# A change to a kernel

A Trainium2 kernel in raw Bass. Each change is traced through the code before it is run; then its result is given, and at the end why.

## The inputs

From the reference program:

~~~python
D_MODEL = 1024
BATCH = 1
SEQ = 512
DEPTH = 2
ATT_HEADS = 8
ATT_KV_HEADS = 2
HEAD_DIM = 64
IDX_HEADS = 8
IDX_DIM = 64
TOPK_MAX = 256
Q_BLOCK = 128
ROPE_THETA = 10000.0
RWKV_HEADS = 4
RWKV_HEAD = 64
RWKV_DECAY_LORA = 32
RWKV_A_LORA = 32
RWKV_MV_LORA = 32
RWKV_GATE_LORA = 64
RWKV_GN_EPS = 64e-5
GDN_HEADS = 4
GDN_HEAD = 64
GDN_CONV = 4
GDN_CHUNK = 64
D_FF = 2816
NORM_EPS = 1e-6
ATT_W = ATT_HEADS * HEAD_DIM
KV_W = ATT_KV_HEADS * HEAD_DIM
RWKV_W = RWKV_HEADS * RWKV_HEAD
GDN_W = GDN_HEADS * GDN_HEAD
MIX_W = ATT_W + RWKV_W + GDN_W
ATT_SPLITS = (ATT_W, KV_W, KV_W, IDX_HEADS * IDX_DIM, IDX_DIM, IDX_HEADS)
RWKV_SPLITS = (RWKV_W, RWKV_W, RWKV_W, RWKV_DECAY_LORA, RWKV_A_LORA, RWKV_GATE_LORA)
GDN_SPLITS = (GDN_W, GDN_W, GDN_W, GDN_W, GDN_HEADS, GDN_HEADS)
RWKV_IN = sum(RWKV_SPLITS)
GROUP_SPLITS = (sum(ATT_SPLITS), RWKV_IN, sum(GDN_SPLITS))
IN_W = sum(GROUP_SPLITS)
GRID_W = 64
CTX_LEN = 256
N_EVEN = (DEPTH + 1) // 2
N_ODD = DEPTH // 2
def setup_inputs(seed=0):
    out = dict(first_inputs(seed))
    for name, value in second_inputs(seed + 1).items():
        if name != "x":
            out[name + "_2"] = value
    return out
def setup_inputs(seed=0):
    import zlib
    import numpy as np
    out = dict(_drawn_inputs(seed))
    spreads = {}
    factors = {'att_q_norm': 8.0,
     'att_k_norm': 8.0,
     'rwkv_a0': 3.08,
     'rwkv_gn_w': 5.625,
     'rwkv_gn_b': 5.206,
     'rwkv_v0': 8.0,
     'rwkv_v_down': 7.233,
     'rwkv_v_up': 7.099,
     'gdn_o_norm': 4.679,
     'ctx_2': 6.401,
     'ada_b_2': 2.751,
     'norm1_g_2': 2.783,
     'norm2_g_2': 4.311,
     'q_norm_g_2': 8.0,
     'kv_norm_g_2': 8.0,
     'q_gain_2': 8.0,
     'k_gain_2': 8.0}
    for name, (base, spread) in spreads.items():
        noise = np.random.default_rng([zlib.crc32(name.encode()), seed]).standard_normal(out[name].shape)
        drawn = base * np.exp(spread * noise) if base else spread * noise
        out[name] = __import__('jax').numpy.asarray(drawn.astype(out[name].dtype))
    for name, factor in factors.items():
        out[name] = (out[name] * factor).astype(out[name].dtype)
    return out
~~~

## The kernel

This version passes the check below. Parts that the changes do not touch are left out, as marked.

~~~python
from contextlib import ExitStack
import numpy as np
import concourse.bass as bass
from concourse import mybir
P = 128
T = 512
D = 1024
KD = D // P
FF = 2816
NF = FF // P
DEPTH = 2
TB = T // P
CTX = 256
TK = T + CTX
HD = 64
QKD = 96
NORM_EPS = 1e-6
RING = 4
FFN_ORDER = (7, 4, 5, 6, 0, 1, 2, 3)
TILE = 1024
# ... lines 21 to 28 left out
PHASES = []
for _layer in range(DEPTH):
    PHASES += [(f"ffn{2 * _layer}", 66), (f"att_in{_layer}", ATT_TILES), (f"rec_in{_layer}", REC_TILES),
               (f"mix_out{_layer}", KD), (f"ffn{2 * _layer + 1}", 66)]
PHASES += [("mla_in", 18), ("mla_q", 4), ("mla_kv", 3), ("mla_out", KD), ("ffn4", 66),
           ("dft_group", 1), ("dft_time", 4), ("fourier_out", KD), ("ffn5", 66)]
BASE = {}
N_TILES = 0
for _name, _n in PHASES:
# ... lines 38 to 43 stand in the diff
PARAMS = [("ffn_g", 6 * KD), ("mix_g", 4 * KD), ("ada_b", ADA_TILES)]
for _layer in range(DEPTH):
    PARAMS += [(f"mu{_layer}", 7)] + [(f"{n}{_layer}", 2) for n in ("w0", "a0", "k_k", "k_a", "r_k", "gn_w", "gn_b")]
# ... lines 47 to 51 left out
for _name, _n in PARAMS:
# ... lines 53 to 57 left out
CONSTS = [("ident", P), ("ones", P), ("ones_head", P), ("rot", P), ("cos", T), ("sin", T), ("strict", P), ("incl", P),
          ("causal_neg", P), ("decay_neg", P), ("sel_pair", 2 * P), ("sel_head", 4 * P), ("eps", 4), ("levels", N_LEVELS * P)]
CONSTS_2 = [("rot2", P), ("cos2", T), ("sin2", T)]
CONST_AT = {}
N_CONSTS = 0
for _name, _n in CONSTS:
# ... lines 64 to 67 left out
for _name, _n in CONSTS_2:
    CONST2_AT[_name] = N_CONSTS_2
    N_CONSTS_2 += _n
EPS_NORM, EPS_L2, EPS_GN, EPS_ONE = range(4)
GN_EPS = 64e-5
L2_EPS = 1e-12
NEG = -1e30
TAKEN = -3e38
TOPK = 128
ROW_WI, ROW_B, ROW_A = 0, 32, 64
# ... lines 78 to 85 stand in the diff
        S = {}
        def sem(*names):
            for name in names:
                S[name] = ctx.enter_context(nc.semaphore(name))
# ... lines 90 to 93 left out
        w_hi = sb("w_hi", [P, RING, TILE], F32R)
# ... lines 95 to 100 left out
        rtok_room = sb("rtok", [P, TB + 1])
        rtok, unused = rtok_room[:, 0:TB], rtok_room[:, TB:TB + 1]
        head_tok = sb("head_tok", [P, 96])
        ada = sb("ada", [P, 2, ADA_TILES])
        gmod = sb("gmod", [P, 2, KD])
# ... lines 106 to 112 left out
        with nc.sbuf_tensor("w_raw", [P, RING, TILE], F32) as w_raw:
            pass
        w_lo = sb("w_lo", [P, RING, TILE], F32R)
        with nc.sbuf_tensor("core_mem", [P, 16, T], F32) as core_mem:
# ... lines 117 to 123 left out
        with ExitStack() as mla_scope:
            def rounded(name, shape):
                return mla_scope.enter_context(nc.sbuf_tensor(name, shape, F32R))
# ... lines 127 to 130 left out
        with ExitStack() as fourier_scope:
            g_hi = fourier_scope.enter_context(nc.sbuf_tensor("g_hi", [P, 16, T], F32R))
            g_lo = fourier_scope.enter_context(nc.sbuf_tensor("g_lo", [P, 16, T], F32R))
        mem = sb("mem", [P, 48, T])
        ps = ctx.enter_context(nc.psum_tensor("ps", [P, 8, T], F32))
        def const(name, lo=0, n=P):
            return consts[:, CONST_AT[name] + lo:CONST_AT[name] + lo + n]
        def param(name, c=0, n=1):
            return params[:, PARAM_AT[name] + c:PARAM_AT[name] + c + n]
# ... lines 140 to 144 left out
        def eps(which):
            return const("eps", which, 1)
# ... lines 147 to 198 left out
        INDEX_PAIRS = [(n, c) for n in (3, 2, 1) for c in range(4)]
        FIRST_INDEX_TILE = 6
        def index_pair(tile):
# ... lines 202 to 208 stand in the diff
                return h_hi, h_lo
            return a_lo[:, 6:6 + KD, :], a_lo[:, 6 + KD:6 + 2 * KD, :]
        def raw_banks(name):
            return 4, 5
# ... lines 213 to 223 stand in the diff
        def probs_unit(i):
            return core_mem[:, S_P + i, :] if i < 2 else sq[:, i - 2, :]
        N_PAIRS = len(ITEMS) // 2
# ... lines 227 to 233 left out
        ctx_sq = flat2[:, 12 * T:12 * T + KD * CTX].rearrange("p (k t) -> p k t", k=KD)
# ... lines 235 to 238 left out
        consts2 = flat2[:, 4 * T:4 * T + N_CONSTS_2]
# ... lines 240 to 244 left out
        MLA_ORDER = (0, 1, 2, 6, 7, 8, 3, 4, 5, *range(9, 18))
        LATENT_BANKS = ((0, None), (1, None), (3, None), (4, 6), (5, 7), (4, 6))
        Q_UNITS, K_UNITS, V_UNITS = 8, KB, KB
# ... lines 248 to 284 left out
        def ada_col(layer, part, k, which=0):
            q = (6 * layer + part) * KD + k
            return ada[:, which, q:q + 1]
        def ada_cols(layer, part, which=0):
            q = (6 * layer + part) * KD
            return ada[:, which, q:q + KD]
        x_loaded = [ctx.enter_context(nc.semaphore(f"x_loaded{s}")) for s in range(2)]
        w_loaded = [ctx.enter_context(nc.semaphore(f"w_loaded{s}")) for s in range(RING)]
        ada_loaded = [ctx.enter_context(nc.semaphore(f"ada_loaded{s}")) for s in range(2)]
        sem("basics_loaded", "consts_loaded", "w_hi_ready", "w_lo_ready", "w_used", "out_stored")
        sem("sq_ready", "ss_ready", "std_ready", "rtok_ready", "rstd_ready", "hf_ready", "h_hi_ready", "h_ready", "x_ready")
        sem("sq_added", "raw_hi", "raw_lo", "raw_used", "raw_scaled", "raw_evened")
        sem("silu_ready", "af_ready", "a_hi_ready", "a_ready", "down_added")
        sem("cond_loaded", "cond_ready", "ada_used")
        sem("dve_order", "act_order")
        sem("ap_ready", "conv_act_v", "gates_moved", "beta_spread", "g_spread", "dt_spread")
        sem("proj_out", "rot_ready", "roped", "head_sq", "head_sum", "head_std", "head_inv", "head_spread", "head_done")
        sem("wi_ready", "v_ready", "v_out", "index_ready", "relu_ready", "score_added", "bonus_taken")
        sem("s_ready", "max_ready", "p_ready", "p_turned", "pt_out", "pv_done", "o_taken", "ot_ready", "y_att_out")
        sem("shifted", "lora_in", "lora_ready", "gates_ready", "decay_in", "decay_ready", "kk_in", "vf_moved", "vd_ready", "vd_out",
            "vu_ready", "v_gate", "bonus_in", "bonus_sum", "rwkv_ready", "turned", "turned_out")
        sem("conv_ready", "sp_in", "sp_ln", "g_ready", "beta_ready", "g_turned", "g_taken", "spread_taken", "eg_ready", "dt_ready",
            "kd_ready", "gdn_ready")
# ... lines 308 to 317 stand in the diff
            first, last = 2 * P, CONST_AT["eps"]
            half = KD // 2
            x_t = io["x_t"].rearrange("(k p) t -> p k t", p=P)
            sp.dma_start(x[:, 0:half, :], x_t[:, 0:half, :]).then_inc(x_loaded[0], 16)
            sp.dma_start(consts[:, 0:first], io["consts"][:, 0:first]).then_inc(S["basics_loaded"], 16)
            levels, merge = CONST_AT["levels"], CONST_AT["levels"] + SMALL_LEVEL * P
            sp.dma_start(consts[:, last:levels], io["consts"][:, last:levels]).then_inc(S["basics_loaded"], 16)
            sp.dma_start(params[:, :], io["params"]).then_inc(S["basics_loaded"], 16)
            sp.dma_start(x[:, half:, :], x_t[:, half:, :]).then_inc(x_loaded[1], 16)
            for s in range(RING):
                sp.dma_start(w_raw[:, s, :], io["tiles"][s]).then_inc(w_loaded[s], 16)
            sp.dma_start(consts[:, first:last], io["consts"][:, first:last]).then_inc(S["consts_loaded"], 16)
            sp.dma_start(consts[:, levels:], io["consts"][:, merge:merge + P]).then_inc(S["consts_loaded"], 16)
            sp.dma_start(lora[:, :, :], io["lora"].rearrange("l p n -> p l n")).then_inc(S["consts_loaded"], 16)
            sp.dma_start(v_down[:, :, :], io["v_down"].rearrange("(c p) n -> p c n", p=P)).then_inc(S["consts_loaded"], 16)
# ... lines 333 to 351 stand in the diff
                sp.wait_ge(S["gates_moved"], 32 * l + 16)
                sp.wait_ge(S["bonus_sum"], l + 1)
                for h in range(4):
                    sp.dma_start(core_mem[HD * (h % 2):HD * (h % 2) + HD, R_SQ + h // 2, :], gates[0, h].partition_broadcast(HD)).then_inc(S["beta_spread"], 16)
                sp.wait_ge(S["g_ready"], l + 1)
                sp.dma_start(gates[1], soft).then_inc(S["gates_moved"], 16)
                sp.wait_ge(S["gates_moved"], 32 * l + 32)
                sp.wait_ge(S["bonus_taken"], l + 1)
                for h in range(4):
                    sp.dma_start(sil[HD * (h % 2):HD * (h % 2) + HD, h // 2, :], gates[1, h].partition_broadcast(HD)).then_inc(S["g_spread"], 16)
                sp.wait_ge(S["conv_ready"], l + 1)
                for h in range(4):
                    sp.dma_start(mem[:, 20:24, blk(2 * (h % 2) + h // 2)], gates[1, h].rearrange("(n t) -> n t", t=P).partition_broadcast(P)).then_inc(S["dt_spread"], 16)
            start = RING
            for l in range(DEPTH):
                stop = BASE[f"mix_out{l}"] + RING
                load_tiles(start, stop)
                spread_gates(l)
                start = stop
# ... lines 371 to 388 stand in the diff
            def due(name, n=1):
                seen[name] = seen.get(name, 0) + n
                return seen[name]
            def link(ins):
                ins.then_inc(S["act_order"], 1)
                act.wait_ge(S["act_order"], due("act_order"))
            def round_tile(t, i=None, step=RING):
                if i is None and t >= stream_tiles:
                    return
                turn = t // RING + 1
                act.wait_ge(w_loaded[t % RING], 16 * turn if i is None else 16 * i + 16 * turn)
                nc.scalar.activation(w_hi[:, t % RING, :], w_raw[:, t % RING, :], ACT.Copy).then_inc(S["w_hi_ready"], 1)
            def square_x(n, k, updates):
                if updates:
                    act.wait_ge(S["x_ready"], KD * (updates - 1) + n + 1)
                else:
                    act.wait_ge(x_loaded[k // (KD // 2)], 16)
                norms = seen.get("norms", 0)
                if n == 0 and norms:
                    act.wait_ge(S["ss_ready"], norms)
                if n > len(squares):
                    act.wait_ge(S["sq_added"], (KD - 2) * norms + n - len(squares))
                nc.scalar.activation(square_slot(n), x[:, k, :], ACT.Square).then_inc(S["sq_ready"], 1)
# ... lines 412 to 415 left out
            def raise_raw(name, k):
                nc.scalar.activation(raw_parts(name)[0][:, k, :], x[:, k, :], ACT.Copy, scale=raw_gain(name, k)).then_inc(S["raw_hi"], 1)
            def norm_raw(name, updates):
                order, base = raw_order(name), BASE[name]
                early, todo = seen.pop("early"), order[seen.pop("raw_early"):]
# ... lines 421 to 425 left out
                nc.scalar.activation(rtok[:, :], ps[:, 7, 0:TB], ACT.Sqrt, scale=1.0 / D, bias=eps(EPS_NORM)).then_inc(S["std_ready"], 1)
                for t in seen.pop("late_tiles"):
# ... lines 428 to 444 left out
            def norm_x(order, updates, between=None, shift=None):
                for n in range(seen.pop("early", 0), KD):
                    square_x(n, order[n], updates)
                    if not updates and 3 <= n < 5:
                        round_tile(n - 3)
                if between:
                    between()
                act.wait_ge(S["ss_ready"], due("norms"))
                nc.scalar.activation(rtok[:, :], ps[:, 7, 0:TB], ACT.Sqrt, scale=1.0 / D, bias=eps(EPS_NORM)).then_inc(S["std_ready"], 1)
                for t in seen.pop("late_tiles"):
                    round_tile(t)
                round_h(range(KD), shift)
# ... lines 457 to 465 left out
                seen["late_tiles"] = [base + KD - 1 + 4]
            def round_h(chunks, shift=None):
                for n, k in enumerate(chunks):
                    act.wait_ge(S["hf_ready"], due("hf_ready"))
                    if shift is None:
                        ins = nc.scalar.activation(h_hi[:, k, :], sil[:, n % 2, :], ACT.Copy)
                    else:
                        ins = nc.scalar.activation(h_hi[:, k, :], sil[:, n % 2, :], ACT.Identity, bias=shift(k))
                    ins.then_inc(S["h_hi_ready"], 1)
# ... lines 475 to 485 left out
            def ffn(n, order, updates, shift=None):
                name = f"ffn{n}"
                base, raw, after = BASE[name], name in RAW, RAW_NEXT.get(name)
# ... lines 489 to 541 left out
                seen["late_tiles"] = [down + NF - 2 + 4, down + NF - 1 + 4]
            act.wait_ge(S["basics_loaded"], 48)
            seen["late_tiles"] = range(2, RING)
# ... lines 545 to 733 left out
            def post(l, updates):
# ... lines 735 to 740 left out
                round_h((2, 3))
                act.wait_ge(S["head_spread"], due("head_spread"))
                head_roots(2, 2, 1.0 / HD, EPS_GN)
                round_h(range(4, KD))
                round_out(BASE[f"mix_out{l}"], updates, RAW_NEXT[f"mix_out{l}"])
            def mla(order, updates):
                base = BASE["mla_in"]
# ... lines 748 to 754 stand in the diff
                def latent(m):
                    bank, ctx_bank = LATENT_BANKS[m]
                    if m < 3:
                        nc.scalar.activation(cq_hi[:, m, :], ps[:, bank, :], ACT.Copy, scale=param("mla_qn", m))
# ... lines 759 to 778 left out
                        nc.scalar.activation(mem2[:, CTX_STD, 0:CTX], ps[:, 6, 0:CTX], ACT.Sqrt, scale=1.0 / D, bias=eps(EPS_NORM)).then_inc(S["ctx_std"], 1)
# ... lines 780 to 790 left out
                def norm_unit(u):
# ... lines 792 to 800 left out
                    bias = eps(EPS_NORM) if u < Q_UNITS else kpe_bias[:, n - TB:n - TB + 1]
# ... lines 802 to 830 left out
                scale = float(QKD ** -0.5)
# ... lines 832 to 842 left out
                round_h(range(KD))
                round_out(BASE["mla_out"], updates)
            def mla_outputs_out():
                t = due("ot") - 1
# ... lines 847 to 864 stand in the diff
                l = int(name[-1]) if name[-1].isdigit() else None
                if name.startswith("ffn"):
                    ffn(l, order, updates, (lambda k: ada_col(l - 4, 3, k)) if l >= 4 else None)
                    updates, order = updates + 1, FFN_ORDER
                if name == "ffn0":
                    act.wait_ge(S["consts_loaded"], 80)
                if name.startswith("rec_in"):
                    attention(l, order, updates)
                if name.startswith("mix_out"):
                    recurrences(l, updates)
                    updates, order = updates + 1, range(KD)
                if name == "mla_out":
                    mla(order, updates)
                    updates, order = updates + 1, range(KD)
                if name == "fourier_out":
                    fourier(order, updates)
                    updates, order = updates + 1, range(KD)
        @block.vector
        def _(dve):
            seen = {}
            def due(name, n=1):
                seen[name] = seen.get(name, 0) + n
                return seen[name]
            def link(ins):
                ins.then_inc(S["dve_order"], 1)
                dve.wait_ge(S["dve_order"], due("dve_order"))
            def split_h(chunks, make, shift=None):
                todo, before = None, seen.get("h_hi_ready", 0)
                for n, k in enumerate(list(chunks) + [None]):
                    if k is not None:
                        if n >= 2:
                            dve.wait_ge(S["h_ready"], before + n - 1)
                        make(k, sil[:, n % 2, :]).then_inc(S["hf_ready"], 1)
                    if todo is not None:
                        dve.wait_ge(S["h_hi_ready"], due("h_hi_ready"))
                        slot, hi = sil[:, (n - 1) % 2, :], h_hi[:, todo, :].bitcast(F32)
                        if shift is None:
                            ins = nc.vector.tensor_tensor(h_lo[:, todo, :], slot, hi, ALU.subtract)
                        else:
                            ins = nc.vector.scalar_tensor_tensor(h_lo[:, todo, :], slot, shift(todo), hi, ALU.add, ALU.subtract)
                        ins.then_inc(S["h_ready"], 1)
                    todo = k
# ... lines 907 to 915 left out
            def lower_raw(name, k):
                hi, lo = raw_parts(name)
                dve.wait_ge(S["raw_hi"], due("raw_hi"))
                nc.vector.scalar_tensor_tensor(lo[:, k, :], x[:, k, :], raw_gain(name, k), hi[:, k, :].bitcast(F32), ALU.mult, ALU.subtract).then_inc(S["raw_lo"], 1)
            def norm_x(gain, shift=None, raw=None):
                todo = raw_order(raw)[seen.pop("raw_early"):] if raw else ()
                for k in todo:
                    lower_raw(raw, k)
                if not seen.get("std_ready"):
                    for n in range(1, KD - 1):
                        add_square(n)
                dve.wait_ge(S["std_ready"], due("std_ready"))
                nc.vector.reciprocal(rtok[:, :], rtok[:, :]).then_inc(S["rtok_ready"], 1)
                dve.wait_ge(S["rstd_ready"], due("rstd_ready"))
                def make(k, slot):
                    return nc.vector.scalar_tensor_tensor(slot, x[:, k, :], gain(k), ps[:, 7, :], ALU.mult, ALU.mult)
                split_h(raw_order(raw) if raw else range(KD), make, shift)
                if raw:
                    link(nc.vector.tensor_copy(raw_rstd(raw), ps[:, 7, :]))
# ... lines 935 to 944 left out
            def ffn(n, gain, shift, gate):
                name = f"ffn{n}"
                base, raw, after = BASE[name], name in RAW, RAW_NEXT.get(name)
# ... lines 948 to 956 left out
                            nc.vector.tensor_tensor(sil[:, 0, :], ps[:, raw_banks(name)[0], :], raw_rstd(name), ALU.mult).then_inc(S["raw_scaled"], 1)
# ... lines 958 to 975 left out
                if n < 4:
# ... lines 977 to 979 left out
                    dve.wait_ge(S["ada_used"], lo + ADA_PER_FFN + 1)
                    for c, tiles in ((0, ADA_PER_FFN), (1, 2 * both)):
# ... lines 982 to 987 stand in the diff
                            dve.wait_ge(S["down_added"], 3 * (NF * n + (NF // 2) * (2 - half) - 1) + d + 1)
                        else:
                            dve.wait_ge(S["w_used"], base + 2 * NF + (NF // 2) * (2 - half))
                        nc.vector.scalar_tensor_tensor(x[:, k, :], ps[:, k, :], gate(k), x[:, k, :], ALU.mult, ALU.add).then_inc(S["x_ready"], 1)
# ... lines 992 to 1019 left out
            def attention(l):
# ... lines 1021 to 1025 left out
                first = seen.get("proj_out", 0)
# ... lines 1027 to 1231 left out
                V.tensor_reduce(EIGHTH, by_16(const("ident")), AX_X, ALU.add)
                V.tensor_reduce(QUARTER, const("ident").rearrange("p (q c) -> p q c", c=32), AX_X, ALU.add)
                link(V.tensor_reduce(EYE16, const("ident").rearrange("p (b c) -> p c b", c=16), AX_X, ALU.add))
# ... lines 1235 to 1386 left out
                    V.tensor_tensor(x[:, k, :], x[:, k, :], ps[:, (k - 1) % KD, :], ALU.add).then_inc(S["x_ready"], 1)
# ... lines 1388 to 1391 left out
            def modulate(layer, part, gain, which=0, slot=0):
                link(nc.vector.scalar_tensor_tensor(gmod[:, slot, :], ada_cols(layer, part + 1, which), 1.0, gain, ALU.add, ALU.mult))
# ... lines 1394 to 1396 left out
                    nc.vector.scalar_tensor_tensor(x[:, k, :], ps[:, (k - 1) % KD, :], ada_col(layer, 2, k), x[:, k, :], ALU.mult, ALU.add).then_inc(S["x_ready"], 1)
                    if k < KD - 1:
                        add_square(k)
            def mla():
# ... lines 1401 to 1404 left out
                def low_part(m):
                    bank, ctx_bank = LATENT_BANKS[m]
                    dve.wait_ge(S["lat_taken"], m + 1)
                    if m < 3:
                        ins = V.scalar_tensor_tensor(cq_lo[:, m, :], ps[:, bank, :], param("mla_qn", m), cq_hi[:, m, :].bitcast(F32), ALU.mult, ALU.subtract)
                    else:
                        for part, source in ((slice(0, T), ps[:, bank, :]), (slice(T, TK), ps[:, ctx_bank, 0:CTX])):
                            ins = V.scalar_tensor_tensor(ckv_lo[:, m - 3, part], source, param("mla_kvn", m - 3), ckv_hi[:, m - 3, part].bitcast(F32), ALU.mult, ALU.subtract)
                    ins.then_inc(S["lat_lo"], 1)
# ... lines 1414 to 1430 left out
                V.tensor_tensor(hc_lo[:, :, :], ctx_x, hc_hi[:, :, :].bitcast(F32), ALU.subtract).then_inc(S["ctx_ready"], 1)
# ... lines 1432 to 1480 left out
                for u in range(QK_UNITS):
                    h, inv, tok, source = unit_heads(u), unit_sums(u), unit_tokens(u), unit_products(u)
# ... lines 1483 to 1499 left out
                scale = float(QKD ** -0.5)
# ... lines 1501 to 1522 left out
            def mla_outputs(items):
# ... lines 1524 to 1526 left out
                link(nc.vector.reciprocal(inv, stat[:, ST_SUM + 8 * g:ST_SUM + 8 * g + 8]))
                o = lambda ap: ap.rearrange("p (h d) -> p h d", d=HD)
                dve.wait_ge(S["ot_ready"], items // 8 - 1)
# ... lines 1530 to 1542 stand in the diff
                if name.startswith("ffn") and l < 4:
                    ffn(l, lambda k: param("ffn_g", KD * l + k), None, lambda k: 0.5)
                if name == "ffn0":
                    dve.wait_ge(S["consts_loaded"], 80)
# ... lines 1547 to 1558 left out
        def _(pe):
            seen = {}
            def due(name, n=1):
                seen[name] = seen.get(name, 0) + n
                return seen[name]
            def products(bank, slot, cols, hi, lo, first, last, w_first=True):
                wh, wl = w_hi[:, slot, cols:cols + P], w_lo[:, slot, cols:cols + P]
# ... lines 1566 to 1575 left out
            def first_tiles(t, banks=(0, 1), order=range(KD)):
                pe.wait_ge(S["w_lo_ready"], t + 2)
                for n, k in enumerate(order):
                    pe.wait_ge(S["h_hi_ready"], due("h_ready"))
                    for r in range(2):
                        block, slot = slice(k * P, (k + 1) * P), (t + r) % RING
# ... lines 1582 to 1584 left out
                    for r in range(2):
                        block, slot = slice(k * P, (k + 1) * P), (t + r) % RING
# ... lines 1587 to 1589 left out
            def sum_squares():
                if not seen.pop("sum_begun", 0):
                    sum_first()
                pe.wait_ge(S["sq_ready"], KD * seen["norms"])
                for j in range(TB):
                    ins = nc.tensor.matmul(ps[:, 7, j:j + 1], square_slot(KD - 1)[:, j * P:(j + 1) * P], const("ones", 0, 1),
                                           start=False, stop=True, skip_group_check=True)
                ins.then_inc(S["ss_ready"], 1)
# ... lines 1598 to 1602 left out
            def norm_sums():
                sum_squares()
                spread_rstd()
# ... lines 1606 to 1608 left out
                    ins = nc.tensor.matmul(ps[:, 7, j * P:(j + 1) * P], rtok[:, j:j + 1].to_broadcast([P, P]), const("ident"), start=True, stop=True)
                ins.then_inc(S["rstd_ready"], 1)
            def raw_tiles(name):
# ... lines 1612 to 1616 left out
                first = seen.get("raw_chunk", 0)
# ... lines 1618 to 1637 left out
            def ffn(n):
# ... lines 1639 to 1688 left out
                    ins = nc.tensor.matmul(ps[:, bank, blk(n)], chunk[:, blk(n)], const("ident"), start=True, stop=True)
# ... lines 1690 to 1732 left out
                            ins = nc.tensor.transpose(ps[:, 7, 8 * n:8 * n + 8], mem[ROW_WI:ROW_WI + 8, U_MISC, blk(n)], const("ident")[0:8, 0:8])
# ... lines 1734 to 1750 left out
                            ins = nc.tensor.transpose(ps[:, 7, blk(n)], mem[:, U_V, blk(n)], const("ident"))
# ... lines 1752 to 1803 left out
                            ins = nc.tensor.transpose(ps[:, 0, 4 * n:4 * n + 4], soft[:, blk(n)], const("ident", ROW_A, 4)[rows, :])
# ... lines 1805 to 1833 left out
                        ins = nc.tensor.transpose(ps[:, 4 + i % 2, blk(j)], probs_unit(i % 4)[:, blk(j)], const("ident"))
# ... lines 1835 to 1869 left out
                    ins = nc.tensor.transpose(ps[:, 4, blk(c)], core_mem[:, S_OUT, blk(c)], const("ident"))
# ... lines 1871 to 1873 left out
                    ins = nc.tensor.transpose(ps[:, bank, blk(n)], src[:, blk(n)], const("ident"))
# ... lines 1875 to 1971 left out
                        ins = nc.tensor.matmul(ps[:, 6, blk(2 + c)], const("ident"), both(vb_t[c]), start=False, stop=True)
# ... lines 1973 to 2039 left out
            def out_tiles(base, order=range(KD)):
                first_tiles(base, (7, 0), order)
                for k in range(2, KD):
                    linear_tile(ps[:, k - 1, :], base + k, between=sum_first if k == KD - 1 else None)
                seen["sum_begun"] = 1
# ... lines 2045 to 2047 left out
            def mla():
# ... lines 2049 to 2051 left out
                for p, m in enumerate(MLA_ORDER):
# ... lines 2053 to 2067 left out
                    else:
                        j, part = (m - 6) // 3, (m - 6) % 3
                        if j == 0 and part < 2:
                            pe.wait_ge(S["lat_lo"], part + 1)
                        if j:
                            pe.wait_ge(S[("c_out", "u_taken", "conv_taken")[part]], j)
                        linear_tile(ps[:, part, :], t)
                    if p == 9:
                        pe.wait_ge(S["lat_lo"], 3)
                        pe.wait_ge(S["lat_added"], 1)
                        for at, chunk in enumerate([mem2[:, CQ_STD, blk(n)] for n in range(TB)] + [ckv_sq[:, 0, blk(n)] for n in range(KB)]):
                            ins = nc.tensor.matmul(ps[:, 3, at:at + 1], chunk, const("ones", 0, 1), start=True, stop=True)
                        ins.then_inc(S["lat_sum"], 1)
# ... lines 2081 to 2087 stand in the diff
                            rows += [const2(name, T)[PE_ROWS, blk(n)] for n in range(TB)]
                        for n, row in enumerate(rows):
                            nc.tensor.transpose(ps[:, 7, 32 * n:32 * n + 32], row, square)
                        for n, name in enumerate(("q_gain", "k_gain")):
                            ins = nc.tensor.matmul(ps[:, 7, 448 + 32 * n:480 + 32 * n], param(name)[PE_ROWS, :].to_broadcast([32, P]), square, start=True, stop=True)
# ... lines 2093 to 2133 left out
                            ins = nc.tensor.transpose(ps[0:QKD, 4 + slot % 4, blk(h)], unit_tokens(u)[:, 4 * x + h, :], const("ident"))
# ... lines 2135 to 2163 left out
                            ins = nc.tensor.transpose(psf[:, 4 * T + j * P:4 * T + (j + 1) * P], probs[(i - 1) % 2][:, blk(j)], const("ident"))
# ... lines 2165 to 2175 left out
                out_tiles(BASE["mla_out"])
            def mla_outputs_turn():
                pe.wait_ge(S["o_taken"], due("o_taken"))
                pe.wait_ge(S["y_att_out"], due("ot") - 1)
                for c in range(4):
# ... lines 2181 to 2219 stand in the diff
                    ffn(l)
                if name == "ffn0":
                    pe.wait_ge(S["consts_loaded"], 80)
                if name.startswith("rec_in"):
                    attention(l)
                if name.startswith("mix_out"):
# ... lines 2226 to 2237 left out
    both = np.stack([g, u], 1).reshape(2 * NF, P, TILE)
    d = down.reshape(NF // 2, 2, P, 2, 4 * P).transpose(3, 0, 2, 1, 4)[::-1].reshape(NF, P, TILE)
    return [both, d]
def _mix_in_columns():
    zero = [3280]
    run = lambda at, n: list(range(at, at + n))
# ... lines 2244 to 2253 left out
def _tile_stream(a):
# ... lines 2255 to 2263 left out
    run = lambda at, n: list(range(at, at + n))
    cols = run(0, 640) + [2208] * HD + run(640, 32) + [2208] * 32
    for j in range(4):
        for part in (1, 2, 0):
# ... lines 2268 to 2315 left out
def _consts():
# ... lines 2317 to 2332 left out
    c["eps"] = np.tile(np.array([[NORM_EPS, L2_EPS, GN_EPS, 1.0]]), (P, 1))
    first = np.concatenate([np.asarray(c[n], f32) for n, _ in CONSTS], 1)
# ... lines 2335 to 2349 left out
    consts, consts_2 = _consts()
# ... lines 2351 to 2353 left out
        "tiles": _tile_stream(a),
# ... lines 2355 to 2364 left out
    io = {n: nc.dram_tensor("in_" + n, v.shape, mybir.dt.from_np(v.dtype), kind="ExternalInput").ap() for n, v in arrays.items()}
# ... lines 2366 to 2369 left out
~~~

## The check

Each version is built for the chip and then run in the instruction-level simulator with its race detector on. The run must end, and the outputs must be finite and agree with the reference within bounds. A version can fail by a data race, a semaphore race, a deadlock, NaN or inf, wrong values, a read of memory that it has not written, or a refusal by the build. The simulator fills memory that was never written with NaN and refuses most reads of bytes that still belong to an earlier tile. The race detector takes semaphore waits and drains, with what follows from them, as order. Queue order serves between TensorE's matmuls and transposes, except in the row-tile case below; on another engine it does not order a compute instruction's write after an earlier compute instruction's read, whatever the distance. It also counts as data races, when nothing orders them, two engines on one PSUM bank and 32-partition quadrant, reads included; two matmuls from different row tiles of one tiling mode into one bank and quadrant; and two Pool instructions in which different Q7 cores both read or both write the same 16 partitions, the cores being counted from each operand's start partition. A wait on an engine's compute instruction covers its earlier compute instructions. Most reads of SBUF or PSUM bytes last written under another tensor's name are refused, padding included.

## Change 1, to the kernel above

~~~diff
--- before.py
+++ after.py
@@ -38,6 +38,10 @@
     BASE[_name] = N_TILES
     N_TILES += _n
 assert N_TILES % RING == 0
+SKIPPED = {"dft_time": 2}
+N_SLOTS = N_TILES - SKIPPED["dft_time"]
+for _name in ("fourier_out", "ffn5"):
+    BASE[_name] -= SKIPPED["dft_time"]
 ADA_TILES = DEPTH * 6 * KD
 ADA_PER_FFN = ADA_TILES // 4
 ADA_CTX = 2 * KD
@@ -78,8 +82,7 @@
 DECAY = float(np.exp(-0.5))
 def build_program(nc, io, out):
     run = [n for n, _ in PHASES]
-    last_tile = max(BASE[n] + dict(PHASES)[n] for n in run)
-    stream_tiles = -(-last_tile // RING) * RING
+    stream_tiles = N_SLOTS
     with ExitStack() as ctx:
         def sb(name, shape, dt=F32):
             return ctx.enter_context(nc.sbuf_tensor(name, shape, dt))
@@ -202,7 +205,7 @@
             p = tile - FIRST_INDEX_TILE
             return p if 0 <= p < len(INDEX_PAIRS) else None
         FROM_LAST = (KD - 1, *range(KD - 1))
-        RAW_NEXT = {"ffn0": "att_in0", "mix_out0": "ffn1", "ffn1": "ffn2", "ffn2": "att_in1", "mix_out1": "ffn3"}
+        RAW_NEXT = {"ffn0": "att_in0", "mix_out0": "ffn1", "ffn1": "ffn2", "ffn2": "att_in1", "mix_out1": "ffn3", "ffn4": "dft_group"}
         RAW = {after: name for name, after in RAW_NEXT.items()}
         def raw_parts(name):
             if RAW[name].startswith("ffn"):
@@ -213,11 +216,25 @@
         def raw_order(name):
             return FFN_ORDER if RAW[name].startswith("ffn") else tuple(range(KD))
         def raw_gain(name, k):
+            if name == "dft_group":
+                return gmod[:, 1, k:k + 1]
             n = int(name[-1])
             return param("ffn_g" if name.startswith("ffn") else "mix_g", KD * n + k)
         def raw_rstd(name):
             return mem[:, 27 if name.startswith("ffn") else 47, :]
         ATT_ORDER = (0, 3, 2, 1)
+        FOLD_PAIRS = [(g, n) for g in (2, 3, 0, 1) for n in range(2)]
+        TIME_CHUNKS = (4, 5, 6, 7, 0, 1, 2, 3)
+        TIME_BANKS = (7, 0, 2, 3, 4, 5, 6, 1)
+        SHIFT_PAIR = 2
+        def fold_banks(p):
+            return ((4, 5), (6, 1), (2, 3))[p % 3]
+        def last_pair(p):
+            return p == len(FOLD_PAIRS) - 1
+        def folds(p):
+            return [mem[:, 32 + 2 * (p % 2) + part, :] for part in range(2)]
+        FOLD_PART = mem[:, 36, :]
+        shift_sum = mem[0:KD // 2, 37, 0:2 * P]
         def out_bank(block):
             return 6 + block % 2
         ITEMS = [(n, c, hh) for n in ATT_ORDER for c in range(4) for hh in range(2)]
@@ -308,10 +325,10 @@
         sem("gram_ready", "gram_taken", "small_ready", "diagonal_ready", "diagonal_spread", "t1_ready", "t1_out", "dx_ready", "merged16", "merged32", "merged64", "a_gram_ready", "a_gram_out",
             "r_ready", "r_out", "u_ready", "u_out", "y_ready", "y_out", "s_next", "s_out")
         sem("mean_ready", "centred")
-        sem("ctx_loaded", "consts2_loaded", "ctx_sq", "ctx_sum", "ctx_std", "ctx_f", "ctx_hi", "ctx_ready", "o_factor",
+        sem("ctx_loaded", "ctx_sq", "ctx_sum", "ctx_std", "ctx_f", "ctx_hi", "ctx_ready", "o_factor",
             "ctx_added", "lat_taken", "lat_lo", "lat_added", "lat_sum", "lat_std", "lat_inv", "c_out", "u_taken", "conv_taken",
             "tables_turned", "tables_ready", "qk_ready", "qk_sq", "qk_sum", "qk_std", "qk_scaled", "qk_done", "qk_turned", "qk_out", "vtok_ready", "vtok_out",
-            "g_done", "g_hi_ready", "g_split")
+            "bank_done", "g_hi_ready", "g_split", "folded")
         block = ctx.enter_context(nc.Block())
         @block.sync
         def _(sp):
@@ -333,19 +350,20 @@
             sp.dma_start(v_up[:, :], io["v_up"]).then_inc(S["consts_loaded"], 16)
             base = BASE["mla_in"]
             reordered = [base + p for p in range(len(MLA_ORDER)) if MLA_ORDER[p] != p]
-            def load_tile(t):
+            def load_tile(t, skipped=0):
                 sp.wait_ge(S["w_used"], t + 1 - RING)
-                sp.dma_start(w_raw[:, t % RING, :], io["tiles"][base + MLA_ORDER[t - base] if t in reordered else t]).then_inc(w_loaded[t % RING], 16)
-            def load_tiles(start, stop):
+                tile = base + MLA_ORDER[t - base] if t in reordered else t + skipped
+                sp.dma_start(w_raw[:, t % RING, :], io["tiles"][tile]).then_inc(w_loaded[t % RING], 16)
+            def load_tiles(start, stop, skipped=0):
                 whole = range(-(-start // RING), stop // RING)
                 for t in range(start, RING * whole.start):
-                    load_tile(t)
+                    load_tile(t, skipped)
                 with sp.Fori(whole.start, whole.stop) as i:
                     for r in range(RING):
                         sp.wait_ge(S["w_used"], RING * i + (r + 1 - RING))
-                        sp.dma_start(w_raw[:, r, :], io["tiles"][RING * i + r]).then_inc(w_loaded[r], 16)
+                        sp.dma_start(w_raw[:, r, :], io["tiles"][RING * i + (r + skipped)]).then_inc(w_loaded[r], 16)
                 for t in range(RING * whole.stop, stop):
-                    load_tile(t)
+                    load_tile(t, skipped)
             def spread_gates(l):
                 sp.wait_ge(S["beta_ready"], l + 1)
                 sp.dma_start(gates[0], mem[ROW_B:ROW_B + 4, U_MISC, :]).then_inc(S["gates_moved"], 16)
@@ -371,18 +389,25 @@
             load_tiles(start, reordered[0])
             for t in reordered:
                 load_tile(t)
-            load_tiles(reordered[-1] + 1, stream_tiles)
+            sines = BASE["dft_time"] + 1
+            load_tiles(reordered[-1] + 1, sines)
+            load_tile(sines, 1)
+            load_tiles(sines + 1, stream_tiles, SKIPPED["dft_time"])
             sp.wait_ge(S["x_ready"], KD * sum(n.startswith("ffn") or n.endswith("_out") or "mix_out" in n for n in run))
             sp.dma_start(out.rearrange("(k p) t -> p k t", p=P), x[:, :, :]).then_inc(S["out_stored"], 16)
             sp.wait_ge(S["vf_moved"], 16)
             sp.wait_ge(S["out_stored"], 16)
         @block.gpsimd
         def _(pool):
+            def low_part(s, count):
+                pool.wait_ge(S["w_hi_ready"], count)
+                nc.gpsimd.tensor_tensor(w_lo[:, s, :], w_raw[:, s, :], w_hi[:, s, :].bitcast(F32),
+                                        ALU.subtract).then_inc(S["w_lo_ready"], 1)
             with pool.Fori(0, stream_tiles // RING) as i:
                 for s in range(RING):
-                    pool.wait_ge(S["w_hi_ready"], RING * i + (s + 1))
-                    nc.gpsimd.tensor_tensor(w_lo[:, s, :], w_raw[:, s, :], w_hi[:, s, :].bitcast(F32),
-                                            ALU.subtract).then_inc(S["w_lo_ready"], 1)
+                    low_part(s, RING * i + (s + 1))
+            for t in range(stream_tiles // RING * RING, stream_tiles):
+                low_part(t % RING, t + 1)
         @block.scalar
         def _(act):
             seen = {}
@@ -748,7 +773,7 @@
                 def load_ctx():
                     act.wait_ge(S["x_ready"], KD * updates)
                     act.dma_start(ctx_x, io["ctx_t"].rearrange("(k p) t -> p k t", p=P)).then_inc(S["ctx_loaded"], 16)
-                    act.dma_start(consts2, io["consts_2"]).then_inc(S["consts2_loaded"], 16)
+                    act.dma_start(consts2, io["consts_2"]).then_inc(S["consts_loaded"], 16)
                 norm_x(order, updates, load_ctx, lambda k: ada_col(0, 0, k))
                 act.wait_ge(S["ctx_loaded"], 16)
                 nc.scalar.activation(ctx_sq, ctx_x, ACT.Square).then_inc(S["ctx_sq"], 1)
@@ -847,18 +872,33 @@
                 act.wait_ge(S["ot_ready"], t + 1)
                 nc.scalar.activation(mem2[:, Y_MLA:Y_MLA + 4, blk(t % TB)], heads(ps[:, 7, :]), ACT.Copy).then_inc(S["y_att_out"], 1)
             def fourier(order, updates):
-                norm_x(order, updates, shift=lambda k: ada_col(1, 0, k))
                 t = BASE["dft_group"]
-                for i in range(16):
-                    if i < 15:
-                        act.wait_ge(S["g_done"], i + 1)
+                seen.pop("raw_early")
+                for n in range(seen.pop("early"), KD):
+                    square_x(n, order[n], updates)
+                for k in order[KD // 2:]:
+                    raise_raw("dft_group", k)
+                act.wait_ge(S["ss_ready"], due("norms"))
+                nc.scalar.activation(rtok[:, :], ps[:, 7, 0:TB], ACT.Sqrt, scale=1.0 / D, bias=eps(EPS_NORM)).then_inc(S["std_ready"], 1)
+                late = list(seen.pop("late_tiles"))
+                act.wait_ge(S["rtok_ready"], seen["norms"])
+                for p, (g, n) in enumerate(FOLD_PAIRS):
+                    if last_pair(p):
+                        act.wait_ge(S["w_used"], t + 1)
                     else:
-                        act.wait_ge(S["w_used"], t + 1)
-                    nc.scalar.activation(g_hi[:, i, :], ps[:, i % 4, :], ACT.Copy).then_inc(S["g_hi_ready"], 1)
+                        act.wait_ge(S["bank_done"], p + 1)
+                    nc.scalar.activation(FOLD_PART, ps[:, fold_banks(p)[0], :], ACT.Copy, scale=rtok[:, n:n + 1]).then_inc(S["raw_scaled"], 1)
+                    for part, source in enumerate(folds(p)):
+                        act.wait_ge(S["folded"], 2 * p + part + 1)
+                        nc.scalar.activation(g_hi[:, 4 * g + 2 * part + n, :], source, ACT.Copy).then_inc(S["g_hi_ready"], 1)
+                    if p in (1, 3):
+                        round_tile(late.pop(0))
+                    if p == SHIFT_PAIR:
+                        nc.scalar.activation(shift_sum, ps[0:KD // 2, 0, 0:2 * P], ACT.Copy, scale=float(T / np.sqrt(T * 256)))
                 round_tile(t + 4)
-                for m in range(4):
-                    round_tile(BASE["dft_time"] + m + 4)
-                round_h(FROM_LAST)
+                round_h(TIME_CHUNKS)
+                for u in range(5, 7):
+                    round_tile(t + u)
                 round_out(BASE["fourier_out"], updates)
             updates, order = 0, range(KD)
             for name in run:
@@ -982,6 +1022,8 @@
                         if tiles:
                             ins = nc.vector.tensor_tensor(ada[:, c, lo:lo + tiles], ada[:, c, lo:lo + tiles], param("ada_b", lo, tiles), ALU.add)
                     link(ins)
+                if after == "dft_group":
+                    modulate(1, 0, param("mix_g", 3 * KD, KD), slot=1)
                 for half in (1, 0):
                     for d, k in enumerate(FFN_ORDER[4 - 4 * half:8 - 4 * half]):
                         if d < 3:
@@ -1530,13 +1572,33 @@
                 nc.vector.tensor_tensor(o(mem2[:, O_MLA, :]), o(ps[:, 6, :]), inv.unsqueeze(2).to_broadcast([P, 8, HD]), ALU.mult).then_inc(S["o_taken"], 1)
             def fourier():
                 V = nc.vector
-                modulate(1, 0, param("mix_g", 3 * KD, KD))
-                norm_x(lambda k: gmod[:, 0, k:k + 1], lambda k: ada_col(1, 0, k))
-                for i in range(16):
-                    dve.wait_ge(S["g_hi_ready"], i + 1)
-                    V.tensor_tensor(g_lo[:, i, :], ps[:, i % 4, :], g_hi[:, i, :].bitcast(F32), ALU.subtract).then_inc(S["g_split"], 1)
-                dve.wait_ge(S["w_used"], BASE["dft_time"] + 4)
-                split_h(FROM_LAST, lambda k, slot: V.tensor_copy(slot, ps[:, k, :]))
+                t, negative = BASE["dft_group"], head_tok[:, 0:TB]
+                seen.pop("raw_early")
+                for k in FFN_ORDER[KD // 2:]:
+                    lower_raw("dft_group", k)
+                dve.wait_ge(S["std_ready"], due("std_ready"))
+                V.reciprocal(rtok[:, :], rtok[:, :]).then_inc(S["rtok_ready"], 1)
+                dve.wait_ge(S["rtok_ready"], seen["std_ready"])
+                link(V.tensor_scalar(negative, rtok[:, :], -1.0, None, ALU.mult))
+                for p, (g, n) in enumerate(FOLD_PAIRS):
+                    far = ps[:, fold_banks(p)[1], :]
+                    dve.wait_ge(S["raw_scaled"], sum(name.startswith("ffn") for name in RAW) + p + 1)
+                    if p >= 2:
+                        dve.wait_ge(S["g_split"], 2 * p - 2)
+                    V.scalar_tensor_tensor(folds(p)[0], far, rtok[:, n + 2:n + 3], FOLD_PART, ALU.mult, ALU.add).then_inc(S["folded"], 1)
+                    V.scalar_tensor_tensor(folds(p)[1], far, negative[:, n + 2:n + 3], FOLD_PART, ALU.mult, ALU.add).then_inc(S["folded"], 1)
+                    for part, source in enumerate(folds(p)):
+                        u = 4 * g + 2 * part + n
+                        dve.wait_ge(S["g_hi_ready"], 2 * p + part + 1)
+                        V.tensor_tensor(g_lo[:, u, :], source, g_hi[:, u, :].bitcast(F32), ALU.subtract).then_inc(S["g_split"], 1)
+                def in_time(c, slot):
+                    j = TIME_CHUNKS.index(c)
+                    if j < KD - 1:
+                        dve.wait_ge(S["bank_done"], len(FOLD_PAIRS) + j)
+                    else:
+                        dve.wait_ge(S["w_used"], t + 3)
+                    return V.tensor_copy(slot.rearrange("p (u two) -> p two u", two=2), ps[:, TIME_BANKS[j], :].rearrange("p (two u) -> p two u", two=2))
+                split_h(TIME_CHUNKS, in_time)
                 add_gated(BASE["fourier_out"], 1)
             for name in run:
                 l = int(name[-1]) if name[-1].isdigit() else None
@@ -2081,7 +2143,7 @@
                     if p == 10:
                         pe.wait_ge(S["lat_taken"], 6)
                         pe.wait_ge(S["lat_lo"], 5)
-                        pe.wait_ge(S["consts2_loaded"], 16)
+                        pe.wait_ge(S["consts_loaded"], 80 + 16)
                         square = const("ident")[PE_ROWS, PE_ROWS]
                         rows = [kpe[PE_ROWS, blk(n)] for n in range(KB)]
                         for name in ("cos2", "sin2"):
@@ -2181,39 +2243,67 @@
                     ins = nc.tensor.transpose(ps[:, 7, blk(c)], mem2[:, O_MLA, blk(c)], const("ident"))
                 ins.then_inc(S["ot_ready"], 1)
             def fourier():
-                norm_sums()
+                updated = KD * [n for n in run if n.startswith("ffn") or n.endswith("_out") or "mix_out" in n].index("ffn4")
                 t = BASE["dft_group"]
+                first = seen.get("raw_chunk", 0)
+                due("raw_chunk", KD)
+                pe.wait_ge(S["x_ready"], updated + 3)
                 pe.wait_ge(S["w_lo_ready"], t + 1)
-                for i in range(16):
-                    g, n = i // 4, i % 4
-                    if n == 0:
-                        pe.wait_ge(S["h_ready"], due("h_ready", 2))
-                    if i >= 4:
-                        pe.wait_ge(S["g_split"], i - 3)
+                table = lambda w, k: w[:, t % RING, k * T:(k + 1) * T]
+                def group_unit(g, n, bank):
                     for k in range(2):
-                        wh, wl = (w[:, t % RING, k * T:(k + 1) * T] for w in (w_hi, w_lo))
+                        wh, wl = table(w_hi, k), table(w_lo, k)
                         lh, ll = (a[:, 2 * g + k, blk(n)] for a in (h_hi, h_lo))
-                        nc.tensor.matmul(ps[:, i % 4, :], lh, wh, start=(k == 0), stop=False)
-                        nc.tensor.matmul(ps[:, i % 4, :], lh, wl, start=False, stop=False)
-                        ins = nc.tensor.matmul(ps[:, i % 4, :], ll, wh, start=False, stop=(k == 1))
-                    ins.then_inc(S["w_used"] if i == 15 else S["g_done"], 1)
-                pe.wait_ge(S["g_split"], 16)
-                for m in range(4):
-                    t = BASE["dft_time"] + m
-                    pe.wait_ge(S["w_lo_ready"], t + 1)
-                    for tc in range(2):
-                        n = 2 * (m % 2) + tc
-                        wh, wl = (w[:, t % RING, tc * T:(tc + 1) * T] for w in (w_hi, w_lo))
-                        for c in range(KD):
-                            at = slice((m // 2) * 2 * P + (c % 2) * P, (m // 2) * 2 * P + (c % 2) * P + P)
-                            lh, ll = (a[:, 4 * (c // 2) + n, at] for a in (g_hi, g_lo))
-                            start, stop = m == 0 and tc == 0, m == 3 and tc == 1
-                            nc.tensor.matmul(ps[:, c, :], lh, wh, start=start, stop=False, skip_group_check=True)
-                            nc.tensor.matmul(ps[:, c, :], lh, wl, start=False, stop=False, skip_group_check=True)
-                            ins = nc.tensor.matmul(ps[:, c, :], ll, wh, start=False, stop=stop, skip_group_check=True)
-                    ins.then_inc(S["w_used"], 1)
+                        nc.tensor.matmul(ps[:, bank, :], lh, wh, start=(k == 0), stop=False)
+                        nc.tensor.matmul(ps[:, bank, :], lh, wl, start=False, stop=False)
+                        ins = nc.tensor.matmul(ps[:, bank, :], ll, wh, start=False, stop=(k == 1))
+                    return ins
+                def shift_products():
+                    for k in range(2):
+                        for w in (w_hi, w_lo):
+                            nc.tensor.matmul(ps[0:KD // 2, 0, 0:2 * P], ada_cols(1, 0)[:, k::2], table(w, k)[:, 0:2 * P].bitcast(F32),
+                                                   start=(k == 0 and w is w_hi), stop=(k == 1 and w is w_lo))
+                for p, (g, n) in enumerate(FOLD_PAIRS):
+                    chunks_in = {0: 4, 4: 6, 6: 8}
+                    if p in chunks_in:
+                        pe.wait_ge(S["raw_hi"], first + chunks_in[p])
+                        pe.wait_ge(S["raw_lo"], first + chunks_in[p])
+                    if p in (1, 2):
+                        pe.wait_ge(S["x_ready"], updated + (6, 8)[p - 1])
+                    if p >= 3:
+                        pe.wait_ge(S["folded"], 2 * (p - 3) + 2)
+                    if p == SHIFT_PAIR:
+                        shift_products()
+                    group_unit(g, n, fold_banks(p)[0])
+                    group_unit(g, n + 2, fold_banks(p)[1]).then_inc(S["w_used" if last_pair(p) else "bank_done"], 1)
+                    if p == 0:
+                        sum_squares()
+                        due("rtok_ready")
+                cosines = BASE["dft_time"]
+                pe.wait_ge(S["w_lo_ready"], cosines + 2)
+                for j, c in enumerate(TIME_CHUNKS):
+                    g, bank = c // 2, TIME_BANKS[j]
+                    pe.wait_ge(S["g_split"], max(4 * (j // 2) + 4, 2 * SHIFT_PAIR + 4))
+                    for part in range(2):
+                        out = ps[:, bank, 2 * P * part:2 * P * part + 2 * P]
+                        for n in range(2):
+                            unit = 4 * g + 2 * part + n
+                            for s, slot in enumerate((cosines, cosines + 1)):
+                                at = slice(2 * P * s + P * (c % 2), 2 * P * s + P * (c % 2) + P)
+                                wh, wl = (w[:, slot % RING, n * T + part:(n + 1) * T:2] for w in (w_hi, w_lo))
+                                lh, ll = (a[:, unit, at] for a in (g_hi, g_lo))
+                                last = n == 1 and s == 1
+                                nc.tensor.matmul(out, lh, wh, start=(n == 0 and s == 0), stop=False, skip_group_check=True)
+                                ins = nc.tensor.matmul(out, lh, wl, start=False, stop=False, skip_group_check=True)
+                                if j == KD - 1 and part == 1 and last:
+                                    ins.then_inc(S["w_used"], 1)
+                                if part == 0 and n == 0 and s == 0:
+                                    nc.tensor.matmul(out[:, 0:1], shift_sum[:, P * (c % 2):P * (c % 2) + P], const("ident")[0:KD // 2, g:g + 1],
+                                                     start=False, stop=False, skip_group_check=True)
+                                ins = nc.tensor.matmul(out, ll, wh, start=False, stop=last, skip_group_check=True)
+                    ins.then_inc(S["bank_done" if j < KD - 1 else "w_used"], 1)
                 pe.wait_ge(S["h_ready"], seen["h_ready"] + 2)
-                out_tiles(BASE["fourier_out"], FROM_LAST)
+                out_tiles(BASE["fourier_out"], TIME_CHUNKS)
             for name in run:
                 l = int(name[-1]) if name[-1].isdigit() else None
                 if name.startswith("ffn"):
~~~

### Trace

1. Hunks in order.
- Globals: SKIPPED, N_SLOTS; bases of fourier_out and ffn5 drop by 2; stream_tiles = N_SLOTS.
- RAW_NEXT gains ffn4→dft_group; raw_gain reads gmod slot 1.
- Tables FOLD_PAIRS, TIME_CHUNKS, TIME_BANKS, fold_banks, folds (mem 32–35), FOLD_PART (mem 36), shift_sum (mem 37).
- Semaphores: consts2_loaded dropped (now consts_loaded), g_done becomes bank_done, folded added.
- SP: load_tile and load_tiles take `skipped`. Pool: a tail loop.
- ACT, DVE and PE: fourier rewritten; ffn modulates slot 1 for dft_group.

2. Tile stream. Let t = BASE["dft_group"]. N_TILES = t + 79 and N_TILES % 4 = 0, so t % 4 = 1. Cosines are slot number t+1, sines t+2, fourier_out starts at t+3. `load_tile(sines, 1)` fetches tile t+3, the old m=2 (sine, n=0,1). Slot t+3 then fetches t+5, the old first fourier_out tile. N_SLOTS % 4 = 2: two tiles come from the SP tail, and Pool's tail loop waits w_hi_ready t+1 for each. The last tile read is N_SLOTS-1+2 = N_TILES-1, in bounds.

3. Do the w_used counts still release the right slots? The last group pair gives t+1. At j=7, part 1, n=1, s=1, the `lh, wl` matmul gives t+2; the last use of cosines was at n=1, s=0, before it. The final `ll, wh` matmul gives t+3. Tile t+5 overwrites the cosines and waits for w_used t+2. The counts agree.

4. Rounding. ffn4 leaves late_tiles t+2 and t+3. These are rounded at p=1 and p=3, then t+4, then after round_h t+5 and t+6, and round_out continues from t+7. PE needs w_lo_ready t+3 before time products and t+5 before out_tiles; both are rounded before ACT could block on them. No cycle appears here.

5. Raw chunks. Raw order is 7,4,5,6,0,1,2,3. Pairs p0–p3 use groups 2,3 (chunks 4–7) and need 4; p4 uses chunks 0,1 and needs 6; p6 uses chunks 2,3 and needs 8. `chunks_in = {0: 4, 4: 6, 6: 8}` matches. gmod slot 1 is written before the ffn4 x updates, and raise_raw comes behind x_ready. How many raises happen early in ffn4 is in left-out lines.

6. Entry into the banks. `updated` = 8*7 = 56. p0 writes banks 4,5 after 59 (chunks 7,4,5 taken). p1 writes 6,1 after 62 (7,4,5,6,0,1 taken). p2 writes 2,3 and the shift writes 0 after 64. All three waits cover the DVE reads of those banks.

7. The fold pipeline. Banks for p0..p7 are (4,5),(6,1),(2,3),(4,5),(6,1),(2,3),(4,5),(6,1). ACT reads the first bank after bank_done p+1 (for the last pair, p7, after w_used t+1); DVE reads the second after raw_scaled 3+p+1 (ffn1, ffn2, ffn3 give 3; the DVE line shown increments once per raw ffn, its surroundings are left out). PE at p3 waits folded 2, at p5 folded 6, at p7 folded 10, meaning both folds of p4. Within the group loop every reuse is closed. FOLD_PART is rewritten only after folded 2p+2; folds(p) is rewritten after g_split 2p-2, so p=2 waits 2.

8. Does shift_sum reach PE in order? ACT writes it between p2's and p3's g_hi. PE waits g_split at least 2*2+4 = 8, and the eighth follows g_hi_ready 8, an ACT instruction after shift_sum. That covers both the write and ACT's read of bank 0, which j=1 overwrites. Bank 7's root read is covered by the same chain.

9. The time products write TIME_BANKS (7,0,2,3,4,5,6,1). Who guards the remaining banks? The only wait is `pe.wait_ge(S["g_split"], max(4 * (j // 2) + 4, 2 * SHIFT_PAIR + 4))`: j=0,1 give 8; j=2,3 give 8; j=4,5 give 12; j=6,7 give 16. Data needs: j=2 is chunk 6, group 3, units from p2 and p3, so 8 suffices for operands.
For bank reuse, j=2 writes bank 2, last filled by p5. ACT reads it in p5's `nc.scalar.activation(FOLD_PART, ps[:, fold_banks(p)[0], :]...)`. g_split 8 shows p3 finished only. PE's strongest other wait is folded 10 at p7, which shows p4's folds finished. ACT's p5 read comes after its p4 g_hi writes, so neither covers it.

10. Is there an indirect path? w_lo_ready t+3 rests on tile t+2, rounded at p=1. raw_hi and raw_lo come before the folds. PE has no h_ready wait until out_tiles. So none. j=3 writes bank 3 while DVE's p5 folds read it as `far` (folded 11, 12): also open.

11. j=4 writes bank 4 with g_split 12 (p5 finished), yet p6 filled bank 4 and ACT reads it in p6; j=5 and bank 5 likewise. j=6,7 wait 16, which closes banks 6 and 1. PE may run j=0 and j=1 in between, but that is time, not an order. The Trainium skill's PSUM page says an engine pair on one bank and quadrant must be separated by a semaphore, and the hardware does not arbitrate.

12. In-time reads: DVE takes bank j after bank_done 8+j. PE raises bank_done 7 times for p0–p6, then j=0 brings it to 8. For j=0 the wait is `len(FOLD_PAIRS) + j` = 8: matched. j=6 waits 14, and 7+7 = 14: matched. j=7 waits w_used t+3. No hang.

13. Forecast. Loads, counts and the semaphore totals hold together, so a hang is unlikely. The unordered reuse of banks 2, 3, 4 and 5 between the fold reads (ACT, DVE) and the time matmuls follows from printed waits on every schedule. A race report is the expected first failure; actual wrong values would depend on timing.

Verdict before the run: it fails with a data race (chance of passing: 8 in 100).

### Result

The version failed with a data race.

~~~text
PsumBankConflict: PSUM bank conflict (core 0): PE WRITE(ps) and the earlier Activation READ(ps) both use PSUM bank 2, partitions 0-31, and nothing orders them: the earlier instruction is Activation instruction #1672 and engine PE is only synchronized with Activation instructions through #1669.
Prior Instruction I-3186 : ACT Activation wait:S[bank_done]>=6 out=[dt.float32@mem_set+18432:[[24576, 128], [1, 512]]] in=[dt.float32@ps_set+1024:[[4096, 128], [1, 512]], 0, dt.float32@rtok_set+1:[[5, 128], [1, 1]], 0] func=ActivationFunctionType.Copy  update:S[raw_scaled]++1
Current Instruction I-18419 :  PE Matmult wait:S[g_split]>=8 out=[dt.float32@ps_set+1024:[[4096, 128], [1, 256]]] in=[dt.float32r@w_hi_set+2048:[[4096, 128], [2, 256]], dt.float32r@g_hi_set+6144:[[8192, 128], [1, 128]]] start_tensor_calc=True stop_tensor_calc=False tile_size=(128, 128) tile_position=(0, 0) 
~~~

## Trying a fix

Step 9 found it: Activation #1672, waiting bank_done>=6, is p5's read; PE's g_split>=8 matmul is j=2 on bank 2. #1669 is p4's read, covered by folded 10. PE needs folded 12, 14 and 16 for later bank pairs; this also closes step 11.

~~~diff
--- before.py
+++ after.py
@@ -2285,4 +2285,5 @@
                     g, bank = c // 2, TIME_BANKS[j]
                     pe.wait_ge(S["g_split"], max(4 * (j // 2) + 4, 2 * SHIFT_PAIR + 4))
+                    pe.wait_ge(S["folded"], 2 * (j // 2) + 10)
                     for part in range(2):
                         out = ps[:, bank, 2 * P * part:2 * P * part + 2 * P]
~~~

Folded 12 follows both DVE reads of p5, and those wait for ACT's raw_scaled, so banks 2 and 3 are free; 14 and 16 do the same for p6 and p7. Every pair is issued before the time loop, so the new waits close no cycle. The remaining risk is a second fault in left-out code or reused memory that the race hid. Chance of passing: 80 in 100.

The patched version passed the check.

The run passed, so this race no longer shows; the patched version was not run on a chip. The patch cures the fault. "PE needs folded 12, 14 and 16" overstates: at j=6 and j=7 `g_split` 16 already covered p=7, and at j=0 and j=1 `folded` 10 repeats p=7's wait. Bank 2 needs only ACT's read, yet its matmuls now also wait for both p=5 folds, an overlap given up. Banks 3, 4 and 5 were not tested alone.

## Why change 1 failed

Two engines on one PSUM bank and 32-partition quadrant need an order, by the check's text. Before the change `pe.wait_ge(S["g_split"], 16)` stood ahead of every time matmul, so all reads of the group banks were done. The Trainium skill's PSUM page says the hardware does not arbitrate and that colliding reads mostly return wrong data, so a chip is exposed when ACT or DVE lags. Not run.

The trace in hindsight. The forecast was right. Step 9 decided it: the `g_split` wait covers the time products' operands but not the bank reuse, and step 10 shut out the indirect paths. The message settles the bank 2 pair. The DVE read of bank 3 (step 10) and the reuse of banks 4 and 5 by j=4 and j=5 (step 11) follow from the printed waits, though no message names them; the patched version orders them too. Step 4's "round_out continues from t+7" rests on left-out lines, as does step 7's claim of three earlier `raw_scaled` increments; step 5 marks its early raises as unprinted.

To carry over. When a new phase reuses PSUM banks that other engines were still reading in the phase before, check for each bank that every other engine's last access to the quadrants the new matmuls write, read or write, is ordered before them, directly or through a chain of waits. Check this separately from whether the matmul operands are ready; one wait may serve both.
